# A change to a kernel

A Trainium2 kernel in raw Bass. Each change is traced through the code before it is run; then its result is given, and at the end why.

## The inputs

From the reference program:

~~~python
D_MODEL = 2048
BATCH = 1
SEQ = 256
DEPTH = 1
DEC_BATCH = 8
DEC_SEQ = 16
PAST_LEN = 128
CHUNK = 64
N_META = 16
D_CONV = D_MODEL // 2
CONV_W = 3
D_SSM = D_MODEL // 2
SSM_H = 16
SSM_G = D_SSM // SSM_H
SSM_P = 64
N_EGROUPS = 4
EXPERTS_PER_GROUP = 8
N_EXPERTS = N_EGROUPS * EXPERTS_PER_GROUP
TOP_K_IN_GROUP = 2
D_EXPERT = D_MODEL // 8
EPS = 1e-6
D_IN = 3 * D_CONV + D_SSM + 2 * D_MODEL
DT_MIN = 1e-3
DT_MAX = 1e-1
kernel_name = "gated_conv_s5_hmoe_stream_step"
_drawn_inputs = setup_inputs
def setup_inputs(seed: int = 0) -> dict:
    key = jax.random.key(seed)
    ks = jax.random.split(key, 32)
    f32 = jnp.float32
    nrm = lambda k, shape, scale: jax.random.normal(k, shape, f32) * scale
    n_idx = jnp.arange(SSM_P, dtype=f32)
    log_dt = jax.random.uniform(ks[9], (DEPTH, SSM_G), f32, math.log(DT_MIN), math.log(DT_MAX))
    return {
        "x_prompt": nrm(ks[0], (BATCH, SEQ, D_MODEL), 1.0),
        "x_sample": nrm(ks[1], (DEC_BATCH, DEC_SEQ, D_MODEL), 1.0),
        "state_conv": nrm(ks[2], (DEPTH, DEC_BATCH, CONV_W - 1, D_CONV), 1.0),
        "state_ssm_re": nrm(ks[3], (DEPTH, DEC_BATCH, SSM_G, SSM_P), 0.1),
        "state_ssm_im": nrm(ks[4], (DEPTH, DEC_BATCH, SSM_G, SSM_P), 0.1),
        "meta_tokens": nrm(ks[5], (N_META, D_MODEL), 1.0),
        "norm1": 1.0 + nrm(ks[6], (DEPTH, D_MODEL), 0.02),
        "w_in": nrm(ks[7], (DEPTH, D_MODEL, D_IN), D_MODEL ** -0.5),
        "conv_w": nrm(ks[8], (DEPTH, CONV_W, D_CONV), CONV_W ** -0.5),
        "lam_re": -0.5 + nrm(ks[10], (DEPTH, SSM_G, SSM_P), 0.01),
        "lam_im": math.pi * n_idx + nrm(ks[11], (DEPTH, SSM_G, SSM_P), 0.01),
        "log_dt": log_dt,
        "ssm_b_re": nrm(ks[12], (DEPTH, SSM_G, SSM_P, SSM_H), (2 * SSM_H) ** -0.5),
        "ssm_b_im": nrm(ks[13], (DEPTH, SSM_G, SSM_P, SSM_H), (2 * SSM_H) ** -0.5),
        "ssm_c_re": nrm(ks[14], (DEPTH, SSM_G, SSM_H, SSM_P), (2 * SSM_P) ** -0.5),
        "ssm_c_im": nrm(ks[15], (DEPTH, SSM_G, SSM_H, SSM_P), (2 * SSM_P) ** -0.5),
        "ssm_d": nrm(ks[16], (DEPTH, D_SSM), 1.0),
        "w_glu": nrm(ks[17], (DEPTH, D_SSM, D_SSM), D_SSM ** -0.5),
        "w_conv_out": nrm(ks[18], (DEPTH, D_CONV, D_MODEL), D_CONV ** -0.5),
        "w_ssm_out": nrm(ks[19], (DEPTH, D_SSM, D_MODEL), D_SSM ** -0.5),
        "w_o": nrm(ks[20], (DEPTH, D_MODEL, D_MODEL), D_MODEL ** -0.5),
        "norm2": 1.0 + nrm(ks[21], (DEPTH, D_MODEL), 0.02),
        "w_coarse": nrm(ks[22], (DEPTH, D_MODEL, N_EGROUPS), D_MODEL ** -0.5),
        "w_fine": nrm(ks[23], (DEPTH, D_MODEL, N_EXPERTS), D_MODEL ** -0.5),
        "w_gate": nrm(ks[24], (DEPTH, N_EXPERTS, D_MODEL, D_EXPERT), D_MODEL ** -0.5),
        "w_up": nrm(ks[25], (DEPTH, N_EXPERTS, D_MODEL, D_EXPERT), D_MODEL ** -0.5),
        "w_down": nrm(ks[26], (DEPTH, N_EXPERTS, D_EXPERT, D_MODEL), D_EXPERT ** -0.5),
        "final_norm": 1.0 + nrm(ks[27], (D_MODEL,), 0.02),
    }
def setup_inputs(seed=0):
    import zlib
    import numpy as np
    out = dict(_drawn_inputs(seed))
    spreads = {}
    factors = {}
    for name, (base, spread) in spreads.items():
        noise = np.random.default_rng([zlib.crc32(name.encode()), seed]).standard_normal(out[name].shape)
        drawn = base * np.exp(spread * noise) if base else spread * noise
        out[name] = __import__('jax').numpy.asarray(drawn.astype(out[name].dtype))
    for name, factor in factors.items():
        out[name] = (out[name] * factor).astype(out[name].dtype)
    return out
~~~

## The kernel

This version passes the check below. Parts that the changes do not touch are left out, as marked.

~~~python
from contextlib import ExitStack
import concourse.bass as bass
from concourse import mybir
F32 = mybir.dt.float32
F32R = mybir.dt.float32r
U32 = mybir.dt.uint32
I32 = mybir.dt.int32
ALU = mybir.AluOpType
ACT = mybir.ActivationFunctionType
AX = mybir.AxisListType
P = 128
L = 16
UW = 256
UK = 8
RAW, SPL = 2, 2
MRAW = 6
# ... lines 17 to 23 left out
def build(nc, ins, outs):
# ... lines 25 to 28 left out
    D = w_in.shape[1]
    DH = w_glu.shape[1]
    NB = x_sample.shape[0]
    NPC = (x_prompt.shape[1] + meta.shape[0]) // L
    NCH = NPC + NB
    T = NCH * L
    KD, KH = D // P, DH // P
    NG, NP_, NH = b_re.shape[1], b_re.shape[2], b_re.shape[3]
    NST = NG * NP_ // P
    SPF = NST // KH
    NE = w_gate.shape[1]
    NEG = w_coarse.shape[2]
# ... lines 41 to 43 left out
    Q = 4
    TQ = T // Q
# ... lines 46 to 52 left out
    with ctx:
        def sb(name, shape, dt=F32):
            return ctx.enter_context(nc.sbuf_tensor(name, shape, dt))
        def sem(name):
            return ctx.enter_context(nc.semaphore(name))
        def dram(name, shape, dt=F32):
            return nc.dram_tensor(name, shape, dt, kind="Internal").ap()
        vbuf = dram("vbuf", (T, D))
# ... lines 61 to 81 left out
        stat = sb("stat", [P, 8, Q])
        base = (nc.sbuf_base + 31) // 32 * 32
        end = nc.sbuf_usable_end
        def at(name, off, shape, dt=F32):
            n = 4
            for s in shape[1:]:
                n *= s
            assert base + off + n <= end, (name, base + off + n, end)
            return nc.alloc_sbuf_tensor_at(name, shape, dt, offset=base + off)
        UNIT = UK * UW
        UB = UNIT * 4
        TB = T * 4
        a_raw, a_spl = 0, RAW * UB
        a_u = a_spl + SPL * 2 * UB
        a_m = a_u + 2 * KD * TB
        a_t = a_m + KD * TB
        a_xs = a_t + 2 * KH * TB
        a_st = a_xs + KH * TB
        a_bc = a_st + 2 * KH * TB
# ... lines 101 to 104 left out
        uHL = at("uHL", a_u, [P, 2, KD, T], F32R)
        mrg = at("mrg", a_m, [P, KD, T])
        zp = at("zp", a_m, [P, KH, L + 2, NCH])
        zl = at("zl", a_m + (KH * (L + 2) * NCH * 4 + 63) // 64 * 64, [P, KH, 2, 1 + NB])
        tHL = at("tHL", a_t, [P, 2, KH, T], F32R)
        xs = at("xs", a_xs, [P, KH, T])
        st = at("st", a_st, [P, 2, L, 2, SPF, NCH])
        gHL = at("gHL", a_st, [P, 2, KH, T], F32R)
        BT = at("BT", a_bc, [P, KH, 2, P])
        CT = at("CT", a_bc + KH * 2 * P * 4, [P, KH, 2, SPF, NH])
        AP_ = at("AP_", a_m + (KD - 2) * TB, [P, 2 * LVL, 2, NST])
# ... lines 116 to 122 stand in the diff
        ldrow = at("ldrow", a_p + 512, [P, 2])
        ldx = at("ldx", a_p + 1024, [P, P])
        crow = at("crow", a_p + 1536, [P, 2, KH, P])
# ... lines 126 to 135 left out
        ctc = at("ctc", a_tmp + 2 * TB + 2048, [P, 2, 2, SPF * 32])
        usc = at("usc", a_tmp + 2 * TB + 4096, [P, 2, T])
        a_gt = a_tmp + 4 * TB + 4096
        cvrow = at("cvrow", a_m + 9 * TB + TB // 2, [P, DH])
# ... lines 140 to 161 stand in the diff
        sg = at("sg", a_r, [P, DE])
        act_ = at("act_", a_r + 1024, [P, DE])
        aTH = at("aTH", a_r + 2048, [P, 2, C], F32R)
        aTL = at("aTL", a_r + 2048 + 1024, [P, 2, C], F32R)
        slots = at("slots", a_k, [P, NE, 2], U32)
        idg = at("idg", a_k + 512, [P, 2], U32)
        ids = at("ids", a_k + 544, [P, 2], U32)
        wk = at("wk", a_k + 1024, [P, 2, Q])
# ... lines 170 to 176 stand in the diff
        i8 = rt("i8", 1536, [P, Q, 8], U32)
        lmask = rt("lmask", 1792, [P, Q, EPG, NEG])
        lfg = rt("lfg", 2816, [P, Q, EPG])
# ... lines 180 to 188 left out
        cex = rt("cex", 8704, [P, Q, NEG])
        lst = rt("lst", 9216, [P, P])
        one = rt("one", 9728, [P, P])
# ... lines 192 to 198 stand in the diff
        oaT = at("oaT", a_m + KD * C * 4, [P, 2, C])
        oslots = at("oslots", a_m + KD * C * 4 + 2 * C * 4 + 64, [P, NITEM, 2], U32)
        yk = at("yk", 0, [P, 2, 2, D])
        fnb = at("fnb", 4 * D * 4, [P, D])
        fsq = at("fsq", 5 * D * 4, [P, 2, D])
        PS = ctx.enter_context(nc.psum_tensor("PS", [P, 8, 512], F32))
        B_BU, B_Y, B_TR = 4, 6, 7
        raw_in = [sem(f"raw_in{s}") for s in range(RAW)]
        hi_done, lo_done, unit_used = sem("hi_done"), sem("lo_done"), sem("unit_used")
        grp_done = sem("grp_done")
        dve_read = sem("dve_read")
        sig_done = sem("sig_done")
# ... lines 211 to 225 left out
        ptr_read = sem("ptr_read")
# ... lines 227 to 238 left out
        y_done, y_read = sem("y_done"), sem("y_read")
# ... lines 240 to 242 left out
        gel_done = sem("gel_done")
        yh_done, yl_done = sem("yh_done"), sem("yl_done")
        gp_done, gh_done, gl_done = sem("gp_done"), sem("gh_done"), sem("gl_done")
        mh_done, ml_done = sem("mh_done"), sem("ml_done")
# ... lines 247 to 250 left out
        hT_done, htr, htk_done = sem("hT_done"), sem("htr"), sem("htk_done")
        hrow = [sem("hrow0"), sem("hrow1")]
        res_done, xst_done, wr_done, mg_done = sem("res_done"), sem("xst_done"), sem("wr_done"), sem("mg_done")
        ldx_done, bb_done, ctz, zl_done, f_sq = (sem("ldx_done"), sem("bb_done"), sem("ctz"), sem("zl_done"),
                                                 sem("f_sq"))
        pst = sem("pst")
        xgz = sem("xgz")
# ... lines 258 to 264 stand in the diff
        es_done, pos_done = sem("es_done"), sem("pos_done")
        rt_done = sem("rt_done")
        sc_out = [sem(f"sc_out{n}") for n in range(8)]
        sl_in = sem("sl_in")
        m_in = [sem(f"m_in{s}") for s in range(MRAW)]
        mhi, mlo = sem("mhi"), sem("mlo")
# ... lines 271 to 285 left out
        def ge(eng, s, v):
            if not (isinstance(v, int) and v <= 0):
                eng.wait_ge(s, v)
        class Own:
            def __init__(self, eng, s, start=0):
                self.eng, self.s, self.n, self.base = eng, s, 0, start
            def __call__(self, ins):
                ins.then_inc(self.s, 1)
                self.n += 1
                self.eng.wait_ge(self.s, self.base + self.n)
            def loop(self, start):
                self.base, self.n = start, 0
# ... lines 298 to 301 left out
        n_gl = n_ga + 3 * KD // 2
# ... lines 303 to 306 left out
        g_ga = g_xb + KH // 2
# ... lines 308 to 310 left out
        NH2, ND2 = KH // 2, KD // 2
# ... lines 312 to 337 left out
        def _(sp):
# ... lines 339 to 341 left out
            def load(n, view, k0, col):
# ... lines 343 to 345 left out
                sp.dma_start(raw[:, s, :].rearrange("p (k c) -> p k c", k=UK),
                             view[:, k0:k0 + UK, bass.ds(col * UW, UW)]).then_inc(raw_in[s], 16)
            for g in range(NH2):
                if g == 1:
                    for c, src in enumerate((b_re, b_im)):
                        sp.dma_start(bnat[:, c], src[0].rearrange("(s g) p h -> (g p) s h", g=2)).then_inc(b_in, 16)
                    for c, src in enumerate((c_re, c_im)):
                        for d in range(2):
                            sp.dma_start(crow[:, c, :, d * NP_:(d + 1) * NP_],
                                          src[0].rearrange("(m g) h p -> (g h) m p", g=P // NH)).then_inc(c_in, 16)
# ... lines 356 to 380 left out
            sp.wait_ge(gl_done, NH2)
# ... lines 382 to 385 left out
            cursor = [0]
            def mload(n, src, k):
                s = cursor[0] % MRAW
# ... lines 389 to 403 stand in the diff
            def load_d(n, e):
                for h in range(2):
                    mload(n + h, w_down_v[e][:, :, h * (D // 2):(h + 1) * (D // 2)], 2)
            sp.wait_ge(ml_done, 4)
# ... lines 408 to 421 left out
            sp.wait_ge(rt_done, 1)
# ... lines 423 to 434 left out
            sp.dma_start(fnb[:, :], bcast(final_norm, D)).then_inc(fn_in, 16)
            yv = ybuf.rearrange("(t k) d -> t k d", k=2)
            def store(q):
                sp.wait_ge(f_out, q + 1)
                for j in range(q * JQ, (q + 1) * JQ):
                    for p0, n, dst in rows_of(j, y_prompt[0], y_sample, None):
                        sp.dma_start(dst, htok[p0:p0 + n, q, :]).then_inc(f_st, 16)
            for q in range(Q):
                ge(sp, f_add, q - 1)
                sp.dma_start(yk[0:TQ, q % 2], yv[q * TQ:(q + 1) * TQ]).then_inc(yk_in[q % 2], 16)
# ... lines 445 to 450 left out
        def _(act):
# ... lines 452 to 473 left out
            def bu_prepare(ft, par):
# ... lines 475 to 478 left out
                for half in range(2):
                    p0, c0 = 64 * half, NH * half
# ... lines 481 to 495 left out
            for q in range(Q):
# ... lines 497 to 499 left out
                act.activation(sq[0:TQ, :], xt[0:TQ, q, :], ACT.Square,
                               accum_out=stat[0:TQ, 0, q:q + 1]).then_inc(ss_done, 1)
# ... lines 502 to 505 left out
            for k in range(KD):
                if k == 0:
                    act.wait_ge(ptr_read, 1)
                act.wait_ge(xtr, k + 1)
                act.activation(uHL[:, 0, k, :], PS[:, k % 4, 0:T], ACT.Copy,
                               scale=vecs[:, k:k + 1]).then_inc(uh_done, 1)
# ... lines 512 to 521 left out
            act.wait_ge(dve_read, NH2)
# ... lines 523 to 531 left out
            for g in range(NH2):
                hi(n_xb + 2 * g + 2)
                if g == 1:
                    act.wait_ge(ptr_read, 13)
# ... lines 536 to 540 left out
                act.activation(tHL[:, 0, 2 * g:2 * g + 2, :], tmp[:, :, :], ACT.Copy).then_inc(th_done, 1)
                hi(n_xb + 2 * g + 3)
            act.nop().then_inc(sig_done, 1)
            for g in range(ND2):
                n = n_ga + 3 * g
                hi(n + 2)
                act.wait_ge(unit_used, n + 2)
                ge(act, dve_read, g + g_ga)
# ... lines 549 to 563 stand in the diff
                b = 2 * (g % 2)
# ... lines 565 to 578 stand in the diff
                    act.wait_ge(unit_used, n + 2)
# ... lines 580 to 598 stand in the diff
                if not tail:
                    hi(n + 3)
            w_o_group(0, 0, False)
            w_o_group(0, 1, False)
            with act.Fori(1, ND2 // 2 - 1) as i:
                w_o_group(i, 0, False)
                w_o_group(i, 1, False)
# ... lines 606 to 627 stand in the diff
                cursor[0] += 1
                assert n0 % MRAW == r
# ... lines 630 to 636 stand in the diff
                    act.activation(xTH[:, 4 * b:4 * b + 4, :].rearrange("p k c -> p (k c)"),
                                   PS[:, 2 + b % 2, 0:4 * C], ACT.Copy).then_inc(xh_done, 1)
            def ah(e):
                act.wait_ge(a_tr, e + 1)
                ge(act, dn_done, e)
                act.activation(aTH[:, :, :].rearrange("p k c -> p (k c)"), PS[:, 1, 0:2 * C],
                               ACT.Copy).then_inc(ah_done, 1)
            def y_out(e):
                act.wait_ge(dn_done, e + 1)
                ge(act, yo_out, e * 16)
                act.activation(yo[0:C, :].rearrange("p (n c) -> p n c", n=4), PS[0:C, 4:8, :],
                               ACT.Copy).then_inc(yo_done, 1)
# ... lines 649 to 652 left out
            act.wait_ge(htr, ND2)
            for s in range(4):
                mhi_(s, 0, s)
            xh(0)
# ... lines 657 to 662 stand in the diff
                    y_out(e - 2)
                n0 = 4
                if not last:
# ... lines 666 to 684 left out
            with act.If(over > 0):
                act.nop().then_inc(o_ye, 1)
                with act.Fori(0, (MORE - 1) * NE) as n:
                    act.wait_ge(o_tr, n + 1)
                    act.activation(oxT[:, :, :].rearrange("p (b k) c -> p b (k c)", b=4), PS[:, 2:6, 0:4 * C],
                                   ACT.Copy).then_inc(o_tc, 1)
# ... lines 691 to 693 left out
                    act.activation(oaT[:, :, :].rearrange("p k c -> p (k c)"), PS[:, 1, 0:2 * C],
                                   ACT.Copy).then_inc(o_ac, 1)
                    act.wait_ge(o_dn, n + 1)
                    act.activation(yo[0:C, :].rearrange("p (n c) -> p n c", n=4), PS[0:C, 4:8, :],
                                   ACT.Copy).then_inc(o_ye, 1)
            act.nop()
            for q in range(Q):
# ... lines 701 to 703 left out
                act.activation(fsq[0:TQ, q % 2, :], htok[0:TQ, q, :], ACT.Square,
                               accum_out=stat[0:TQ, 4, q:q + 1]).then_inc(f_ss, 1)
# ... lines 706 to 708 left out
        def _(pe):
            PT = (spH, spL)
            batch = [0]
# ... lines 712 to 753 left out
            def group(n, b, rhs, units=2):
                for u in range(units):
                    products(n + u, b, rhs, u * UK, u == 0, u == units - 1)
# ... lines 757 to 792 left out
            pe.wait_ge(ptr_read, batch[0])
# ... lines 794 to 796 left out
            for i in range(NH2):
                for c in range(2):
                    pe.wait_ge(dve_read, 2 * i + g_cv + c - 1)
# ... lines 800 to 811 left out
            for g in range(ND2):
                n = n_ga + 3 * g
                pe.wait_ge(dve_read, g + g_ga - 1)
# ... lines 815 to 817 left out
                pe.wait_ge(dve_read, g + g_ga)
                ge(pe, tl_done, NH2)
                group(n + 2, 2, tHL, 1)
            pe.wait_ge(y_read, KH)
# ... lines 822 to 826 left out
            for g in range(NH2):
                if g == 0:
                    pe.wait_ge(yl_done, 2)
                    pe.wait_ge(sig_done, ND2 + 1)
                elif g == 1:
# ... lines 832 to 847 stand in the diff
                    ge(pe, htk_done, 2 * g + m - 1)
                    for q in range(Q):
                        ins = pe.transpose(PS[0:TQ, 4 + m, q * P:(q + 1) * P], hT[:, h, m, q * TQ:(q + 1) * TQ],
# ... lines 851 to 858 left out
            def w_o_group(i, h, first):
                g, n = 2 * i + h, n_wo + 4 * i + 2 * h
                if isinstance(g, int) and g == 0:
                    pe.wait_ge(sig_done, 2 * ND2 + NH2 + 1)
                    pe.wait_ge(ml_done, 2)
                elif isinstance(g, int) and g == 1:
                    pe.wait_ge(dve_read, g_ga + 2 * ND2)
# ... lines 866 to 868 left out
                if isinstance(g, int) and g == 0:
                    pe.wait_ge(ml_done, 4)
# ... lines 871 to 874 left out
                pe.wait_ge(xst_done, g + 1)
# ... lines 876 to 879 left out
                ins.then_inc(res_done, 1)
            w_o_group(0, 0, True)
            w_o_group(0, 1, False)
            with pe.Fori(1, ND2 // 2) as i:
# ... lines 884 to 890 stand in the diff
                    pe.matmul(PS[0:TQ, 7, q * NE:(q + 1) * NE], lst[0:TQ, 0:TQ] if r == q else one[0:TQ, 0:TQ],
                              esum[0:TQ, r, :], start=r == 0, stop=r == q)
# ... lines 893 to 906 left out
            def gate_up(e, n0):
                pe.wait_ge(xl_done, e * 4 + 4)
                ge(pe, am_done, e)
                for half in range(2):
                    pe.wait_ge(mlo, n0 + 2 * half + 2)
# ... lines 912 to 917 left out
                    ins.then_inc(gu_full if half else gu_half, 1)
# ... lines 919 to 924 left out
            def down(e, n0):
                pe.wait_ge(al_done, e + 1)
                ge(pe, yo_done, e)
                pe.wait_ge(mlo, n0 + 2)
# ... lines 929 to 979 left out
        def _(dve):
# ... lines 981 to 991 left out
            TT, TS = dve.tensor_tensor, dve.tensor_scalar
            def correct(ft, x):
                par = ft % 2
                cc = Own(dve, d_cc, ft * 4 * (L - 1) + 16 * x)
                shape = [P, 2, SPF, NPC - 1]
# ... lines 997 to 1121 left out
            for c in range(2):
                for b in range(2):
                    dve.wait_ge(ptr, k + 1)
                    for half in range(2):
                        p = slice(64 * half, 64 * half + 64)
                        src = PS[p, 6 + k % 2, :].rearrange("p (f s g h) -> p f s g h", f=4, s=SPF, g=2)[:, :, :, half, :]
# ... lines 1128 to 1166 left out
            dve.wait_ge(dve_read, g_xb)
# ... lines 1168 to 1172 left out
            dve.tensor_copy(zp[:, :, 0:2, NPC:NCH].rearrange("p t k b -> p t b k"),
                            PS[:, 6 + k % 2, 0:2 * NB * KH].rearrange("p (t b k) -> p t b k", t=KH, k=2)).then_inc(d_in, 1)
            dve.wait_ge(d_in, own.n)
            dve.nop().then_inc(ptr_read, 1)
            k += 1
            for g in range(NH2):
# ... lines 1179 to 1190 left out
                dve.wait_ge(unit_used, n + 2)
# ... lines 1192 to 1194 left out
                dve.nop().then_inc(dve_read, 1)
                if g == 0:
                    for b in range(2):
                        dve.wait_ge(ptr, k + 1)
                        dve.tensor_copy(cvrow[0:2 * (1 + NB), 512 * b:512 * (b + 1)],
                                        PS[0:2 * (1 + NB), 6 + k % 2, :]).then_inc(ptr_read, 1)
# ... lines 1201 to 1203 left out
                TT(tHL[:, 1, 2 * g:2 * g + 2, :], tmp[:, :, :], tHL[:, 0, 2 * g:2 * g + 2, :].bitcast(F32),
                   ALU.subtract).then_inc(tl_done, 1)
            dve.wait_ge(out_in, 16 * 4)
            for g in range(ND2):
# ... lines 1208 to 1221 stand in the diff
                    rows = NST if x % 3 == 0 else P
                    ins = dve.tensor_copy(frow[0:rows, x, :], PS[0:rows, 6 + k % 2, P * (x - x0):P * (x - x0 + 1)])
                ins.then_inc(ptr_read, 1)
                k += 1
            for g in range(NH2):
                lo(n_gl + g + 2)
# ... lines 1228 to 1255 stand in the diff
                    dve.tensor_copy(htok[0:TQ, :, bass.ds((2 * g + m2) * P, P)],
                                    PS[0:TQ, 4 + m2, :].rearrange("p (q c) -> p q c", q=Q)).then_inc(htk_done, 1)
            def w_o_group(i, h, first, last):
# ... lines 1259 to 1267 left out
            with dve.Fori(1, ND2 // 2 - 1) as i:
                w_o_group(i, 0, False, False)
                w_o_group(i, 1, False, False)
# ... lines 1271 to 1284 stand in the diff
            TT(cex[t], lg[t, :, 0:NEG], bc(r(0), NEG), ALU.subtract).then_inc(r_arg, 1)
            R(dve.memset(cpad[t], -3.0e38))
            R(dve.tensor_copy(cpad[t, :, 0:NEG], lg[t, :, 0:NEG]))
            for q in range(Q):
                R(dve.max(m8[t, q], cpad[t, q]))
# ... lines 1290 to 1296 stand in the diff
                 oh4[t].unsqueeze(2).to_broadcast([TQ, Q, EPG, NEG]), ALU.mult))
            R(dve.tensor_reduce(lfg[t], lmask[t], AX.X, ALU.add))
            for q in range(Q):
                R(dve.max(v8[t, q], lfg[t, q]))
            TT(r(2), v8[t, :, 1], v8[t, :, 0], ALU.subtract).then_inc(r_arg, 1)
# ... lines 1302 to 1304 left out
            R(dve.tensor_copy(r(5), j8[t, :, 1]))
            for kk in range(2):
                R(dve.scalar_tensor_tensor(out=r(10 + kk), in0=r(1), scalar=float(EPG), in1=r(4 + kk),
# ... lines 1308 to 1320 stand in the diff
                R(TT(ep[t, kk], pos, ek[t, kk], ALU.mult))
                R(dve.tensor_reduce(r(12 + kk), ep[t, kk], AX.X, ALU.add))
            R(dve.tensor_reduce(rs[t, 18, 0:1], PS[t, 7, Q * NE:(Q + 1) * NE], AX.X, ALU.max))
# ... lines 1324 to 1332 left out
            R(dve.scalar_tensor_tensor(out=trow[t].rearrange("p q k -> p k q"), in0=r(12, 14), scalar=float(NITEM),
                                       in1=r(10, 12), op0=ALU.mult, op1=ALU.add))
            for kk in range(2):
# ... lines 1336 to 1354 stand in the diff
                    TT(xTL[:, 4 * b:4 * b + 4, :].rearrange("p k c -> p (k c)"), PS[:, 2 + b % 2, 0:4 * C],
                       xTH[:, 4 * b:4 * b + 4, :].rearrange("p k c -> p (k c)").bitcast(F32),
                       ALU.subtract).then_inc(xl_done, 1)
            def al(e):
                dve.wait_ge(ah_done, e + 1)
                TT(aTL[:, :, :].rearrange("p k c -> p (k c)"), PS[:, 1, 0:2 * C],
                   aTH[:, :, :].rearrange("p k c -> p (k c)").bitcast(F32), ALU.subtract).then_inc(al_done, 1)
# ... lines 1362 to 1411 left out
        def _(pool):
# ... lines 1413 to 1415 left out
            pool.affine_select(out=ident[:, :], in_=ident[:, :], compare_op=ALU.not_equal, fill=1.0, base=0,
                               pattern=[[-1, P]], channel_multiplier=1).then_inc(idn, 1)
# ... lines 1418 to 1429 left out
            with pool.Fori(0, KH // 2) as i:
                for par in range(2):
                    ft = 2 * i + par
                    f = bass.ds(ft * SPF, SPF)
                    for dst, src in zip(coef, (A1, A2)):
                        pool.tensor_copy(dst[:, :, :], src[:, :, f]).then_inc(cf_done, 1)
# ... lines 1436 to 1441 left out
                    for j in range(L):
                        c0 = NPC if j == 0 else 0
# ... lines 1444 to 1448 left out
                    for lv in range(LVL):
                        n = NPC - (1 << lv)
                        t1, t2 = [x[:, 0:2 * SPF * n].rearrange("p (c s h) -> p c s h", c=2, s=SPF) for x in (tA, tB)]
# ... lines 1452 to 1468 stand in the diff
                for kk in range(2):
                    pool.indirect_dma_start(
# ... lines 1471 to 1482 stand in the diff
                                        in_offset=bass.IndirectOffsetOnAxis(ap=idg[0:C, 0:1], axis=0),
                                        bounds_check=T - 1, oob_is_err=False).then_inc(s, 16)
            def scatter(s):
# ... lines 1486 to 1543 left out
~~~

## The check

Each version is built for the chip and then run in the instruction-level simulator with its race detector on. The run must end, and the outputs must be finite and agree with the reference within bounds. A version can fail by a data race, a semaphore race, a deadlock, NaN or inf, wrong values, a read of memory that it has not written, or a refusal by the build. The simulator fills memory that was never written with NaN and refuses most reads of bytes that still belong to an earlier tile.

## Change 1, to the kernel above

~~~diff
--- before.py
+++ after.py
@@ -116,7 +116,6 @@
         assert 2 * LVL * 2 * NST * 4 <= 2 * TB
         xt = at("xt", a_m, [P, Q, D])
         sq = at("sq", a_st, [P, D])
-        mjunk = at("mjunk", 4 * UB, [P, D])
         farc = at("farc", a_st + D * 4, [P, NITEM * 2], U32)
         a_p = (a_m + Q * D * 4 + 63) // 64 * 64
         vrow = at("vrow", a_p, [P, P])
@@ -140,22 +139,26 @@
         assert KH * (L + 2) * NCH * 4 + 640 <= 9 * TB + TB // 2 and 9 * TB + TB // 2 + DH * 4 <= (KD - 2) * TB
         gt = at("gt", a_gt, [P, T])
         frow = at("frow", a_gt, [P, 6, P])
-        xt2 = at("xt2", a_t, [P, Q, D])
-        assert a_t + Q * D * 4 <= a_st + 2 * KH * TB
-        a_h = (a_t + Q * D * 4 + 31) // 32 * 32
-        htok = at("htok", a_h, [P, Q, D])
+        a_h = a_t + Q * D * 4
+        htok = at("htok", a_t, [P, Q, D])
+        xt2 = at("xt2", a_h, [P, Q, D])
+        assert a_h >= a_xs and a_h + Q * D * 4 <= a_bc + 2 * KH * P * 4
         a_w = a_h + Q * D * 4
         hT = at("hT", a_w, [P, 2, 2, T])
         g2b = at("g2b", a_w + 4 * TB, [P, D])
         a_k = a_w + 4 * TB + D * 4
-        mraw = at("mraw", 6 * 2 * UB, [P, MRAW, UNIT])
+        SQ1 = D * 3 // 4
+        mjunk = at("mjunk", a_m, [P, SQ1])
+        mraw_a = at("mraw_a", 6 * 2 * UB, [P, MRAW // 2, UNIT])
+        mraw_b = at("mraw_b", a_h, [P, MRAW // 2, UNIT])
+        mraw = [t[:, x, :] for t in (mraw_a, mraw_b) for x in range(MRAW // 2)]
         M_ORDER = (1, 2, 0, 3, 4, 5)
-        assert 13 * UB >= a_m and 15 * UB <= a_t and 16 * UB <= a_t + 5120 and 18 * UB <= a_t + 24576
+        assert 13 * UB >= a_m and 15 * UB <= a_t
         mH = at("mH", 0, [P, 6, UNIT], F32R)
         mL = at("mL", 6 * UB, [P, 6, UNIT], F32R)
         xTH = at("xTH", a_k + 1152, [P, KD, C], F32R)
         xTL = at("xTL", a_k + 1152 + KD * C * 4, [P, KD, C], F32R)
-        xg = at("xg", a_t + 24576, [P, D])
+        xg = at("xg", a_h + 24576, [P, D])
         assert 24576 + D * 4 <= Q * D * 4
         yo = at("yo", a_w + 4 * TB, [P, D])
         a_r = a_w
@@ -170,7 +173,7 @@
         flag = at("flag", a_k + 1024 + 64, [P, 1], I32)
         wr = at("wr", a_k + 1152, [P, KD, NR])
         xst = at("xst", a_k + 1152 + KD * NR * 4, [P, Q, UW])
-        rt = lambda name, off, shape, dt=F32: at(name, a_t + off, shape, dt)
+        rt = lambda name, off, shape, dt=F32: at(name, a_spl + SPL * UB + off, shape, dt)
         lg = rt("lg", 0, [P, Q, NR])
         cpad = rt("cpad", 1024, [P, Q, 8])
         m8 = rt("m8", 1280, [P, Q, 8])
@@ -192,7 +195,6 @@
         iota_e = rt("iota_e", 10240, [P, NE])
         toki = rt("toki", 10368, [P, Q])
         cnt = rt("cnt", 10496, [P, NE])
-        vst = at("vst", a_t + 13312, [P, 2, D // 2])
         ogu = at("ogu", 0, [P, 2, KD, DE])
         odn = at("odn", 2 * KD * DE * 4, [P, 2, D])
         oxT = at("oxT", a_m, [P, KD, C])
@@ -258,7 +260,9 @@
         lg_done = sem("lg_done")
         g2_in = sem("g2_in")
         h_ss, h_rs = sem("h_ss"), sem("h_rs")
-        v_done, v_out = sem("v_done"), [sem("v_out0"), sem("v_out1")]
+        rn_done = sem("rn_done")
+        g_done = sem("g_done")
+        v_done, v_out = sem("v_done"), sem("v_out")
         r_exp, r_arg = sem("r_exp"), sem("r_arg")
         rdc = sem("rdc")
         cst = sem("cst")
@@ -389,15 +393,14 @@
                 cursor[0] += 1
                 if isinstance(n, int) and n == 2:
                     sp.wait_ge(htr, ND2)
+                    sp.wait_ge(h_ss, 2 * Q)
                 if isinstance(n, int) and n == 3:
-                    sp.wait_ge(rt_done, 1)
-                if isinstance(n, int) and n == 4:
-                    sp.wait_ge(sl_in, 16)
-                if isinstance(n, int) and n == 5:
-                    for v in v_out:
-                        sp.wait_ge(v, 16 * Q)
+                    for q in range(Q):
+                        sp.wait_ge(v_done, q + 1)
+                        sp.dma_start(vbuf[q * TQ:(q + 1) * TQ, :], xt2[0:TQ, q, :]).then_inc(v_out, 16)
+                    sp.wait_ge(v_out, 16 * Q)
                 ge(sp, mlo, n - MRAW + 1)
-                sp.dma_start(mraw[:, M_ORDER[s], :].rearrange("p (k c) -> p k c", k=k), src).then_inc(m_in[s], 16)
+                sp.dma_start(mraw[M_ORDER[s]].rearrange("p (k c) -> p k c", k=k), src).then_inc(m_in[s], 16)
             def load_gu(n, e, half):
                 mload(n, w_gate_v[e][:, half * UK:(half + 1) * UK, :], UK)
                 mload(n + 1, w_up_v[e][:, half * UK:(half + 1) * UK, :], UK)
@@ -549,15 +552,17 @@
                 act.wait_ge(tl_done, NH2)
                 act.activation(tmp[:, :, :], PS[:, 0:2, 0:T], ACT.Sigmoid).then_inc(sig_done, 1)
                 hi(n + 3)
+                if g == ND2 - 1:
+                    act.wait_ge(gel_done, KH)
+                    act.wait_ge(y_done, KH)
+                    for c in range(2):
+                        act.activation(gHL[:, 0, 4 * c:4 * c + 4, :], xs[:, 4 * c:4 * c + 4, :],
+                                       ACT.Copy).then_inc(yh_done, 1)
                 hi(n + 4)
             act.wait_ge(y_done, KH)
             for c0, src in ((0, w_coarse), (NEG, w_fine)):
                 act.dma_start(wr[:, :, c0:c0 + src.shape[2]],
                               src[0].rearrange("(k p) n -> p k n", p=P)).then_inc(wr_in, 16)
-            act.wait_ge(unit_used, n_gl)
-            act.wait_ge(gel_done, KH)
-            for c in range(2):
-                act.activation(tHL[:, 0, 4 * c:4 * c + 4, :], xs[:, 4 * c:4 * c + 4, :], ACT.Copy).then_inc(yh_done, 1)
             for g in range(NH2):
                 act.wait_ge(unit_used, n_gl + g + 1)
                 ge(act, gp_done, g)
@@ -565,14 +570,16 @@
                 act.activation(tmp[:, :, :], PS[:, b:b + 2, 0:T], ACT.Sigmoid).then_inc(sig_done, 1)
                 hi(n_gl + g + 2)
                 act.wait_ge(gp_done, g + 1)
-                act.activation(gHL[:, 0, 2 * g:2 * g + 2, :], xs[:, 2 * g:2 * g + 2, :], ACT.Copy).then_inc(gh_done, 1)
+                act.activation(tHL[:, 0, 2 * g:2 * g + 2, :], xs[:, 2 * g:2 * g + 2, :], ACT.Copy).then_inc(gh_done, 1)
             act.wait_ge(ptr_read, 15)
             for c, (dp, ds_) in enumerate(((nre_p, nre_s), (nim_p, nim_s))):
                 act.dma_start(dp[0].rearrange("b (s g) p -> (b s) (g p)", g=2), frow[0:NST, 3 * c, :]).then_inc(out_in, 16)
                 rows = ds_[0].rearrange("b (s g) p -> (b s) (g p)", g=2)
                 for m in range(2):
                     act.dma_start(rows[m * P:(m + 1) * P, :], frow[:, 3 * c + 1 + m, :]).then_inc(out_in, 16)
-            with act.Fori(0, ND2 // 2) as i:
+            def merged_hi(c):
+                act.activation(uHL[:, 0, 4 * c:4 * c + 4, :], mrg[:, 4 * c:4 * c + 4, :], ACT.Copy).then_inc(mh_done, 1)
+            def gb_so(i, last=False):
                 for h in range(2):
                     n, g = n_gb + 6 * i + 3 * h, 2 * i + h
                     hi(n + 2)
@@ -580,19 +587,32 @@
                     act.wait_ge(mg_done, g + 1)
                     act.activation(tmp[:, :, :], PS[:, 0:2, 0:T], ACT.Sigmoid).then_inc(sig_done, 1)
                     hi(n + 3)
+                    if last and h == 1:
+                        for c in range(3):
+                            merged_hi(c)
+                        act.wait_ge(mg_done, ND2 + 1)
+                        merged_hi(3)
                     hi(n + 4)
-            act.wait_ge(mg_done, ND2 + 1)
-            for c in range(4):
-                act.activation(uHL[:, 0, 4 * c:4 * c + 4, :], mrg[:, 4 * c:4 * c + 4, :], ACT.Copy).then_inc(mh_done, 1)
+            with act.Fori(0, ND2 // 2 - 1) as i:
+                gb_so(i)
+            gb_so(ND2 // 2 - 1, True)
             act.dma_start(g2b[:, :], bcast(norm2[0], D)).then_inc(g2_in, 16)
             act.wait_ge(out_in, 16 * 10)
             act.wait_ge(xt2_in, 16 * 3 * L)
+            def squares(x, c0, c1):
+                for q in range(Q):
+                    ge(act, h_ss, Q * x // 4 + q)
+                    act.activation(mjunk[0:TQ, 0:c1 - c0], htok[0:TQ, q, c0:c1], ACT.Square,
+                                   accum_out=stat[0:TQ, x, q:q + 1]).then_inc(h_ss, 1)
             def w_o_group(i, h, tail):
                 g, n = 2 * i + h, n_wo + 4 * i + 2 * h
                 if not tail:
                     hi(n + 2)
                 ge(act, res_done, g)
                 act.activation(xst[0:TQ], xt2[0:TQ, :, bass.ds(g * UW, UW)], ACT.Copy).then_inc(xst_done, 1)
+                if tail:
+                    act.wait_ge(htk_done, 2 * SQ1 // UW)
+                    squares(0, 0, SQ1)
                 act.wait_ge(res_done, g + 1)
                 ge(act, htr, g - 1)
                 act.activation(hT[:, h], PS[:, 2 * h:2 * h + 2, 0:T], ACT.Copy).then_inc(hT_done, 1)
@@ -606,22 +626,18 @@
             w_o_group(ND2 // 2 - 1, 0, False)
             w_o_group(ND2 // 2 - 1, 1, True)
             act.wait_ge(htk_done, 2 * ND2)
-            for q in range(Q):
-                if q:
-                    act.wait_ge(h_ss, q)
-                act.activation(mjunk[0:TQ, :], htok[0:TQ, q, :], ACT.Square,
-                               accum_out=stat[0:TQ, 0, q:q + 1]).then_inc(h_ss, 1)
+            squares(4, SQ1, D)
             act.wait_ge(h_rs, 1)
             act.activation(stat[0:TQ, 2, :], stat[0:TQ, 1, :], ACT.Sqrt).then_inc(a_in_, 1)
+            act.wait_ge(rn_done, 1)
+            act.wait_ge(g_done, ND2)
+            for q in range(Q):
+                act.activation(xt2[0:TQ, q, :], xt2[0:TQ, q, :], ACT.Copy, scale=stat[0:TQ, 3, q:q + 1]) \
+                    .then_inc(v_done, 1)
             act.wait_ge(r_arg, 1)
             act.activation(cex[0:TQ], cex[0:TQ], ACT.Exp).then_inc(r_exp, 1)
             act.wait_ge(r_arg, 2)
             act.activation(rs[0:TQ, 3, :], rs[0:TQ, 2, :], ACT.Exp).then_inc(r_exp, 1)
-            for m in range(2 * Q):
-                act.wait_ge(v_done, m + 1)
-                q, half = m // 2, m % 2
-                act.dma_start(vbuf[q * TQ:(q + 1) * TQ, half * (D // 2):(half + 1) * (D // 2)],
-                              vst[0:TQ, half, :]).then_inc(v_out[half], 16)
             cursor = [0]
             def mhi_(n0, e, s, free=None):
                 r = cursor[0] % MRAW
@@ -630,7 +646,7 @@
                 act.wait_ge(m_in[r], e * 16 + 16 * ((n0 - r) // MRAW + 1))
                 if free is not None:
                     ge(act, *free)
-                act.activation(mH[:, s, :], mraw[:, M_ORDER[r], :], ACT.Copy).then_inc(mhi, 1)
+                act.activation(mH[:, s, :], mraw[M_ORDER[r]], ACT.Copy).then_inc(mhi, 1)
             def xh(e):
                 for b in range(4):
                     act.wait_ge(xg_tr, e * 4 + b + 1)
@@ -657,6 +673,8 @@
             def body(e, first, second, last):
                 if not first:
                     ah(e - 1)
+                    if second:
+                        act.wait_ge(sl_in, 16)
                     for h in range(2):
                         mhi_(2 + h, e, 4 + h, (dn_done, e - 1))
                 if not (first or second):
@@ -832,16 +850,15 @@
                     pe.wait_ge(dve_read, g_ga + ND2)
                 else:
                     pe.wait_ge(sig_done, ND2 + g)
-                group(n_gl + g, 2 * (g % 2), tHL, 1)
-            pe.wait_ge(ptr_read, batch[0])
-            pe.wait_ge(gl_done, NH2)
+                group(n_gl + g, 2 * (g % 2), gHL, 1)
             with pe.Fori(0, ND2 // 2) as i:
                 for h in range(2):
                     n, g = n_gb + 6 * i + 3 * h, 2 * i + h
                     pe.wait_ge(sig_done, g + ND2 + NH2 + 1)
                     group(n, 0, uHL)
                     pe.wait_ge(dve_read, g + g_ga + ND2)
-                    group(n + 2, 2, gHL, 1)
+                    ge(pe, gl_done, NH2)
+                    group(n + 2, 2, tHL, 1)
             def after(g, h, first, last=False):
                 pe.wait_ge(hT_done, g + 1)
                 for m in range(2):
@@ -884,7 +901,7 @@
                 w_o_group(i, 0, False)
                 w_o_group(i, 1, False)
             after(ND2 - 1, 1, False, True)
-            pe.wait_ge(cst, 6)
+            pe.wait_ge(cst, 4)
             pe.wait_ge(es_done, 1)
             for q in range(Q):
                 for r in range(q + 1):
@@ -1208,14 +1225,15 @@
                 n = n_ga + 3 * g
                 lo(n + 2)
                 lo(n + 3)
+                if g == ND2 - 1:
+                    for c in range(2):
+                        dve.wait_ge(yh_done, c + 1)
+                        TT(gHL[:, 1, 4 * c:4 * c + 4, :], xs[:, 4 * c:4 * c + 4, :], gHL[:, 0, 4 * c:4 * c + 4, :].bitcast(F32),
+                           ALU.subtract).then_inc(yl_done, 1)
                 dve.wait_ge(unit_used, n + 3)
                 dve.wait_ge(sig_done, g + 2)
                 TT(mrg[:, 2 * g:2 * g + 2, :], PS[:, 2:4, 0:T], tmp[:, :, :], ALU.mult).then_inc(dve_read, 1)
                 lo(n + 4)
-            for c in range(2):
-                dve.wait_ge(yh_done, c + 1)
-                TT(tHL[:, 1, 4 * c:4 * c + 4, :], xs[:, 4 * c:4 * c + 4, :], tHL[:, 0, 4 * c:4 * c + 4, :].bitcast(F32),
-                   ALU.subtract).then_inc(yl_done, 1)
             for x0, x1 in ((0, 4), (4, 6)):
                 dve.wait_ge(ptr, k + 1)
                 for x in range(x0, x1):
@@ -1228,28 +1246,36 @@
                 dve.wait_ge(sig_done, ND2 + g + 2)
                 TT(xs[:, 2 * g:2 * g + 2, :], xs[:, 2 * g:2 * g + 2, :], tmp[:, :, :], ALU.mult).then_inc(gp_done, 1)
                 dve.wait_ge(gh_done, g + 1)
-                TT(gHL[:, 1, 2 * g:2 * g + 2, :], xs[:, 2 * g:2 * g + 2, :], gHL[:, 0, 2 * g:2 * g + 2, :].bitcast(F32),
+                TT(tHL[:, 1, 2 * g:2 * g + 2, :], xs[:, 2 * g:2 * g + 2, :], tHL[:, 0, 2 * g:2 * g + 2, :].bitcast(F32),
                    ALU.subtract).then_inc(gl_done, 1)
             dve.wait_ge(wr_in, 32)
             TT(wr[:, :, :], wr[:, :, :], vecs[:, O_N2:O_N2 + KD].unsqueeze(2).to_broadcast([P, KD, NR]),
                ALU.mult).then_inc(wr_done, 1)
             dve.nop().then_inc(mg_done, 1)
-            with dve.Fori(0, ND2 // 2) as i:
+            def merged_lo(c):
+                dve.wait_ge(mh_done, c + 1)
+                TT(uHL[:, 1, 4 * c:4 * c + 4, :], mrg[:, 4 * c:4 * c + 4, :], uHL[:, 0, 4 * c:4 * c + 4, :].bitcast(F32),
+                   ALU.subtract).then_inc(ml_done, 1)
+            def gb_so(i, last=False):
                 for h in range(2):
                     n, g = n_gb + 6 * i + 3 * h, 2 * i + h
                     lo(n + 2)
                     lo(n + 3)
+                    if last and h == 1:
+                        for c in range(3):
+                            merged_lo(c)
                     dve.wait_ge(unit_used, n + 3)
                     dve.wait_ge(sig_done, g + ND2 + NH2 + 2)
                     TT(tmp[:, :, :], PS[:, 2:4, 0:T], tmp[:, :, :], ALU.mult).then_inc(dve_read, 1)
                     dve.wait_ge(dve_read, g + g_ga + ND2 + 1)
                     TT(mrg[:, bass.ds(2 * g, 2), :], mrg[:, bass.ds(2 * g, 2), :], tmp[:, :, :],
                        ALU.add).then_inc(mg_done, 1)
+                    if last and h == 1:
+                        merged_lo(3)
                     lo(n + 4)
-            for c in range(4):
-                dve.wait_ge(mh_done, c + 1)
-                TT(uHL[:, 1, 4 * c:4 * c + 4, :], mrg[:, 4 * c:4 * c + 4, :], uHL[:, 0, 4 * c:4 * c + 4, :].bitcast(F32),
-                   ALU.subtract).then_inc(ml_done, 1)
+            with dve.Fori(0, ND2 // 2 - 1) as i:
+                gb_so(i)
+            gb_so(ND2 // 2 - 1, True)
             def rows_out(g):
                 for m2 in range(2):
                     dve.wait_ge(hrow[m2], g + 1)
@@ -1271,14 +1297,16 @@
             w_o_group(ND2 // 2 - 1, 0, False, False)
             w_o_group(ND2 // 2 - 1, 1, False, True)
             rows_out(ND2 - 1)
-            dve.wait_ge(h_ss, Q)
+            R = Own(dve, rdc)
+            dve.wait_ge(h_ss, 2 * Q)
+            R(TT(stat[0:TQ, 0, :], stat[0:TQ, 0, :], stat[0:TQ, 4, :], ALU.add))
             TS(stat[0:TQ, 1, :], stat[0:TQ, 0, :], 1.0 / D, EPS, ALU.mult, ALU.add).then_inc(h_rs, 1)
             dve.wait_ge(a_in_, Q + 1)
-            R = Own(dve, rdc)
             t = slice(0, TQ)
             r = lambda a, b=None: rs[t, a, :] if b is None else rs[t, a:b, :]
             bc = lambda ap, n: ap.unsqueeze(2).to_broadcast([TQ, Q, n])
-            R(dve.reciprocal(stat[t, 3, :], stat[t, 2, :]))
+            dve.reciprocal(stat[t, 3, :], stat[t, 2, :]).then_inc(rn_done, 1)
+            dve.wait_ge(rn_done, 1)
             dve.wait_ge(htr, ND2)
             R(TT(lg[t], PS[t, 6, 0:Q * NR].rearrange("p (q n) -> p q n", q=Q), bc(stat[t, 3, :], NR), ALU.mult))
             R(dve.tensor_reduce(r(0), lg[t, :, 0:NEG], AX.X, ALU.max))
@@ -1290,7 +1318,7 @@
             for q in range(Q):
                 R(dve.max_index(i8[t, q], m8[t, q], cpad[t, q]))
             R(dve.tensor_copy(r(1), i8[t, :, 0]))
-            dve.wait_ge(cst, 6)
+            dve.wait_ge(cst, 4)
             iot = lambda n: iota_e[t, 0:n].unsqueeze(1).to_broadcast([TQ, Q, n])
             R(TT(oh4[t], iot(NEG), bc(r(1), NEG), ALU.is_equal))
             R(TT(lmask[t], lg[t, :, NEG:].rearrange("p q (g e) -> p q e g", g=NEG),
@@ -1308,13 +1336,6 @@
                                            op0=ALU.mult, op1=ALU.add))
                 R(TT(ek[t, kk], iot(NE), bc(r(10 + kk), NE), ALU.is_equal))
             TT(esum[t], ek[t, 0], ek[t, 1], ALU.add).then_inc(es_done, 1)
-            dve.wait_ge(r_exp, 2)
-            R(dve.tensor_reduce(r(6), cex[t], AX.X, ALU.add))
-            R(dve.reciprocal(r(7), r(6)))
-            R(TS(r(8), r(3), 1.0, None, ALU.add))
-            R(dve.reciprocal(r(9), r(8)))
-            R(TT(wk[t, 0, :], r(9), r(7), ALU.mult))
-            R(TT(wk[t, 1, :], wk[t, 0, :], r(3), ALU.mult))
             dve.wait_ge(pos_done, 1)
             pos = PS[t, 7, 0:Q * NE].rearrange("p (q e) -> p q e", q=Q)
             for kk in range(2):
@@ -1336,19 +1357,19 @@
                 R(dve.tensor_copy(tval[t, :, kk, 0], toki[t, :]))
                 R(TS(tval[t, :, kk, 1], toki[t, :], 2.0, float(kk), ALU.mult, ALU.add))
             dve.nop().then_inc(rt_done, 1)
-            dve.wait_ge(g2_in, 16)
-            for m2 in range(2 * Q):
-                q, half = m2 // 2, m2 % 2
-                ge(dve, v_out[half], 16 * q)
-                c = slice(half * (D // 2), (half + 1) * (D // 2))
-                dve.scalar_tensor_tensor(out=vst[t, half, :], in0=htok[t, q, c], scalar=stat[t, 3, q:q + 1],
-                                         in1=g2b[t, c], op0=ALU.mult, op1=ALU.mult).then_inc(v_done, 1)
+            dve.wait_ge(r_exp, 2)
+            R(dve.tensor_reduce(r(6), cex[t], AX.X, ALU.add))
+            R(dve.reciprocal(r(7), r(6)))
+            R(TS(r(8), r(3), 1.0, None, ALU.add))
+            R(dve.reciprocal(r(9), r(8)))
+            R(TT(wk[t, 0, :], r(9), r(7), ALU.mult))
+            R(TT(wk[t, 1, :], wk[t, 0, :], r(3), ALU.mult))
             cursor = [0]
             def mlo_(n0, e, s):
                 rr = cursor[0] % MRAW
                 cursor[0] += 1
                 dve.wait_ge(mhi, e * 6 + n0 + 1)
-                TT(mL[:, s, :], mraw[:, M_ORDER[rr], :], mH[:, s, :].bitcast(F32), ALU.subtract).then_inc(mlo, 1)
+                TT(mL[:, s, :], mraw[M_ORDER[rr]], mH[:, s, :].bitcast(F32), ALU.subtract).then_inc(mlo, 1)
             def xl(e):
                 for b in range(4):
                     dve.wait_ge(xh_done, e * 4 + b + 1)
@@ -1452,17 +1473,23 @@
                         a1, a2 = [cpow[:, 2 * lv + x, :, :].unsqueeze(3).to_broadcast([P, 2, SPF, n]) for x in (0, 1)]
                         steps(k, t1, t2, st[:, par, L - 1, :, :, 0:n], a1, a2, st[:, par, L - 1, :, :, 1 << lv:NPC])
                     pool.nop().then_inc(loc_done, 1)
-            pool.wait_ge(res_done, ND2)
-            pool.memset(one[:, :], 1.0).then_inc(cst, 1)
-            pool.iota(iota_e[:, :], pattern=[[1, NE]], base=0, channel_multiplier=0,
-                      allow_small_or_imprecise_dtypes=True).then_inc(cst, 1)
-            pool.iota(toki[:, :], pattern=[[TQ, Q]], base=0, channel_multiplier=1,
-                      allow_small_or_imprecise_dtypes=True).then_inc(cst, 1)
-            pool.wait_ge(cst, 3)
-            pool.affine_select(out=lst[:, :], in_=one[:, :], compare_op=ALU.is_gt, fill=0.0, base=0,
-                               pattern=[[1, P]], channel_multiplier=-1).then_inc(cst, 1)
-            pool.memset(xg[:, :], 0.0).then_inc(cst, 1)
-            pool.memset(cnt[:, :], 0.0).then_inc(cst, 1)
+            pool.wait_ge(g2_in, 16)
+            for g in range(ND2):
+                if g == ND2 - 1:
+                    pool.wait_ge(res_done, ND2)
+                    pool.memset(one[:, :], 1.0).then_inc(cst, 1)
+                    pool.iota(iota_e[:, :], pattern=[[1, NE]], base=0, channel_multiplier=0,
+                              allow_small_or_imprecise_dtypes=True).then_inc(cst, 1)
+                    pool.iota(toki[:, :], pattern=[[TQ, Q]], base=0, channel_multiplier=1,
+                              allow_small_or_imprecise_dtypes=True).then_inc(cst, 1)
+                    pool.wait_ge(cst, 3)
+                    pool.affine_select(out=lst[:, :], in_=one[:, :], compare_op=ALU.is_gt, fill=0.0, base=0,
+                                       pattern=[[1, P]], channel_multiplier=-1).then_inc(cst, 1)
+                c = slice(g * UW, (g + 1) * UW)
+                pool.wait_ge(htk_done, 2 * g + 2)
+                pool.wait_ge(xst_done, g + 1)
+                TT(xt2[0:TQ, :, c], htok[0:TQ, :, c], g2b[0:TQ, c].unsqueeze(1).to_broadcast([TQ, Q, UW]),
+                   ALU.mult).then_inc(g_done, 1)
             pool.wait_ge(tab_ok, 16)
             pool.wait_ge(rt_done, 1)
             for q in range(Q):
@@ -1471,12 +1498,13 @@
                         out=tab[:, :], out_offset=bass.IndirectOffsetOnAxis(ap=trow[0:TQ, q, kk:kk + 1], axis=0),
                         in_=tval[0:TQ, q, kk, :], in_offset=None, bounds_check=C * NITEM - 1,
                         oob_is_err=False).then_inc(sc_out[2 * q + kk], 16)
+            pool.wait_ge(v_out, 16 * Q)
+            pool.memset(xg[:, :], 0.0).then_inc(xgz, 1)
+            pool.wait_ge(xgz, 1)
             for x in range(8):
                 pool.wait_ge(sc_out[x], 16)
             pool.dma_start(slots[0:C, :, :], tab.rearrange("(s i) v -> s i v", i=NITEM)[:, 0:NE, :]).then_inc(sl_in, 16)
             pool.wait_ge(sl_in, 16)
-            for half in range(2):
-                pool.wait_ge(v_out[half], 16 * Q)
             def gather(s):
                 pool.nop().then_inc(pl, 1)
                 pool.indirect_dma_start(out=xg[0:C, :], out_offset=None, in_=vbuf[:, :],
~~~

### Trace

1. The diff in order.
 - Addresses: `mjunk` moves to `a_m` with 1536 columns, `htok` to `a_t`, `xt2` to `a_h`. `mraw` splits into `mraw_a` and `mraw_b`, `xg` moves to `a_h + 24576`, `rt` tiles move to `a_spl + SPL*UB`, `vst` goes.
 - Semaphores: `rn_done` and `g_done` are new, `v_out` becomes one.
 - SP: waits at n = 2, 3, 4 and 5 change, and SP stores `vbuf`.
 - ACT: GLU input goes to `gHL`, its result to `tHL`. The last gate group is peeled, squares are split, `xt2` is scaled, and a `sl_in` wait is added.
 - PE: operands swap, `ptr_read` and `gl_done` waits go or move, `cst` is 4.
 - DVE mirrors these changes and computes `wk` after `rt_done`.
 - Pool: norm multiplies are added, the `cnt` memset goes, `xg` is zeroed later with `xgz`.

2. Addresses. NPC = 17, NCH = 25, T = 400, TB = 1600, UB = 8192. So a_spl = 16384, a_u = 49152, a_m = 100352, a_t = 125952, a_xs = 151552, a_st = 164352, a_bc = 189952, a_h = 158720, a_w = 191488. The old rounded a_h was also 158720, so nothing above it moves. The new assert holds: 158720 >= 151552 and 191488 <= 198144. `mraw_a` is 98304..122880, `htok` 125952..158720, `mraw_b` 158720..183296, and `xg` 183296..191488, ending with `xt2`.

3. Does the early `gHL` write hit live `st`? ACT waits `gel_done, KH` and `y_done, KH` first; DVE waits `yh_done`. `st` has two parities for eight ft, so final states must be kept elsewhere for most ft. The lines that copy the last ones are left out; no printed line shows a late reader.

4. Can that wait deadlock at g = 7? ACT has issued `hi(n + 2)`, the sigmoid and `hi(n + 3)`; DVE has issued `lo(n + 2)` and `lo(n + 3)` before waiting on `yh_done`. PE's `group(n + 2, 2, tHL, 1)` needs only `dve_read` of g = 6, the `tl_done` count already awaited at g = 0, and those units. Both waits formerly stood after this loop with no gelu or Y work printed between. No cycle appears.

5. `tHL` now takes the GLU result. ACT writes it after `unit_used, n_gl + g + 1`, past every `group(n + 2, 2, tHL, 1)`. PE reads it in the next phase after `ge(pe, gl_done, NH2)`. The removed `ptr_read` wait guarded banks 6 and 7; DVE's `frow` copies precede `gl_done`, and that phase writes banks 0 to 3 only, so the order is recovered.

6. First output-gate group into banks 0 and 1: `sig_done >= 8+4+1 = 13` covers the nop, eight and four sigmoids. Banks 2 and 3 were read by the same sigmoids. `xt2` is loaded after SP's `gl_done, NH2`: the last `gp_done` needed `sig_done` 13, so PE has left `gHL`, and the last subtract has left `xs`.

7. Peeled group g = 7. `merged_hi(0..2)` reads mrg 0..11, groups 0 to 5; ACT already waited `mg_done >= 8`. Chunk 3 waits for 9. `uHL` is overwritten after `unit_used, n + 2`, when both uHL units are consumed. DVE runs chunks 0 to 2, multiplies, adds, increments `mg_done`, then runs chunk 3. PE needs no `hi(n + 4)` for unit n+2, so ACT's wait for 9 ends. The loop has 3 trips, i = 0..2, then i = 3: all 8 groups once.

8. Split squares. The tail waits `htk_done >= 12`, six chunks of 256 = 1536 columns. Chunk 5 needs `hT_done` 6, given earlier. PE in group 7 needs `xst_done` 8, incremented before this wait. The second pass waits h_ss 4..7, so `mjunk` writes are ordered; DVE waits 8 and adds rows 0 and 4 through `R`. `mjunk` is 100352..106496: slot 1 begins exactly at 106496, and slot 0 (n = 2) waits `h_ss, 2 * Q`.

9. Pool multiply, g = 0, middle, 7: `htk_done >= 2g+2` gives both 128-column halves, and `xst_done >= g+1` frees the same `xt2` columns from ACT. Operands are SBUF [100,4,256], legal for GPSIMD, which cannot access PSUM. ACT then waits `g_done` 8 and `rn_done`, scales in place, and increments `v_done` per q.

10. `vbuf`: SP at n = 3 waits each `v_done`, starts four DMAs and waits 64. The Trainium skill's DMA page says two DMAs sharing a semaphore make intermediate counts unreliable; only the full total is awaited here, by SP and by Pool. Then `mraw_b` and `xg` may be overwritten. SP's n = 0 to 2 loads do not depend on n = 3, and `v_done` needs nothing SP issues later, so there is no cycle.

11. `rt` is 32768..43392, inside spL and later mH slots 4 and 5. Pool's first constants wait `res_done, ND2`, after the last spL read; DVE's writes wait `htr`. Preamble mH slots 0 to 3 end at 32768, touching nothing. Could slots 4 and 5 be written while DVE still reads `cex`, now after `rt_done`? ACT first does `xh(0)`, needing the gather, hence `sl_in`. Batch 2 reuses bank 2, which DVE's `xl` must release after the `wk` work; the PE wait for that is left out. The e = 1 write also follows `ah(0)`, which needs gate and up, hence `xl_done` 4. That closes it for the printed slot writes.

12. Constants: one, two iotas and `lst` make 4, matching both `cst` waits. `cnt` loses its memset; no printed line reads it, though lines 1324 to 1332 are left out. `xgz` existed before; any other increment is unseen. Pool increments it and waits for 1 before gathering.

13. Own count: one add added, one reciprocal removed, so `R` totals agree. `rn_done` orders `stat` 3 for ACT and DVE. `g2b` shares bytes with `yo`, but ACT passed `g_done` 8 before `y_out`.

14. Weighing: no printed line gives a fault. The riskiest new access is the `mraw_b` load over `xt2`, closed by `sp.wait_ge(v_out, 16 * Q)`; next is `gHL` over `st`, closed by `gel_done` and `y_done` as far as printed. Unseen uses of `cnt`, `xgz` and `st` leave residual risk. The forecast is a pass.

Verdict before the run: it passes the check (chance of passing: 77 in 100).

### Result

The version failed with a data race.

~~~text
RaceCondition: Single-core race (core 0)
WRITE(tmp_76) without proper synchronization with prior op READ(tmp_76) which is DVE instruction #793, but this WRITE is only synchronized with DVE instructions through #792.
Prior Instruction I-7906 : DVE TensorTensor wait:S[sig_done]>=9 out=[dt.float32@mrg_53_set+5600:[[6400, 128], [1, 800]]] in=[dt.float32@PS_set+1024:[[4096, 128], [512, 2], [1, 400]], dt.float32@tmp_76_set:[[800, 128], [1, 800]]] op=AluOpType.mult  update:S[dve_read]++1
Current Instruction I-1249 : ACT Activation wait:S[unit_used]>=57 out=[dt.float32@tmp_76_set:[[800, 128], [1, 800]]] in=[dt.float32@PS_set:[[4096, 128], [512, 2], [1, 400]], 0, 1, 0] func=ActivationFunctionType.Sigmoid  update:S[sig_done]++1
~~~

## Trying a fix

The ACT write of `tmp` waits `unit_used` 57. It is the GLU sigmoid of g = 0, since its wait is `n_gl + g + 1`. The unfinished DVE read is the gate multiply of g = 7: `sig_done` 9 is `g + 2`, and 5600 is row 14 of `mrg`. PE's first GLU group waits `yl_done` 2. Before the change DVE issued both `yl_done` subtracts after that multiply, so unit 57 implied that it had finished. The peeled block puts them before it, and the order now stops at the instruction before #793. `ge(act, gp_done, g)` asks nothing at g = 0. ACT therefore needs `dve_read` at `g_ga + ND2`, the count PE already awaits at GLU g = 1. A wait in ACT keeps PE's early start. Later GLU sigmoids wait `gp_done`, and the output-gate ones `mg_done`, so none of them has the slip.

~~~diff
--- before.py
+++ after.py
@@ -565,4 +565,6 @@
                               src[0].rearrange("(k p) n -> p k n", p=P)).then_inc(wr_in, 16)
             for g in range(NH2):
+                if g == 0:
+                    act.wait_ge(dve_read, g_ga + ND2)
                 act.wait_ge(unit_used, n_gl + g + 1)
                 ge(act, gp_done, g)
~~~

The eighth gate multiply raises `dve_read` to `g_ga + ND2`, so ACT cannot overwrite `tmp` before that read ends. The multiply needs only `sig_done` 9, `yh_done` 2 and finished units, and ACT's part in all of these was issued earlier, so no cycle arises. The next `dve_read` increment needs a later sigmoid and is ordered after the wait. What remains is a hidden second fault, most likely around `xgz`, `cnt` or the moved tiles, whose other uses are left out. Chance of passing: 76 in 100.

The patched version passed the check.

The pass confirms that ACT lacked the last gate product's `dve_read` count. The patched version was not run on a chip. The patch cures the fault and keeps the early `gHL` copies; ACT's first GLU sigmoid only gives up running before that product.

## Why change 1 failed

The deciding rule comes from the message and from the Trainium skill's overview: engines order only through semaphores, and unsynchronised access to the same memory is a real hazard. What protected `tmp` before the change was DVE's queue order, passed on to ACT through PE. A chip has the same missing order and could multiply by the wrong gate. How often the timing would expose it was not measured.

The trace in hindsight. Step 4 is right about deadlock but incomplete. It followed the moved subtracts only for deadlock, noting that DVE issues `lo(n + 2)` and `lo(n + 3)` before waiting on `yh_done`. It never asked what the `yl_done` count had guaranteed to its waiter. No step visited `tmp` at the border between the gate loop and the GLU loop, so the pass in step 14 rested on an unchecked handover. Its statement that no printed line gives a fault was false.

The printed code shows the gap. In the gate loop ACT has `ge(act, dve_read, g + g_ga)` before its sigmoid. The GLU loop had no such wait until the patched version added one at its first group.

Step 7 handled the similar peel for `merged_lo` without this question. There the product precedes `merged_lo(3)`, so `ml_done` 4 still implies it.

To carry over. When an increment is moved ahead of another instruction on its engine, list every waiter of that semaphore and the engines that wait on those waiters in turn. For each, check which reads and writes, such as the read of a shared scratch tile, the increment had implied finished through queue order, and whether another wait still covers them.
